# A change to a kernel

A Trainium2 kernel in Tile. Each change is traced through the code before it is run; then its result is given, and at the end why.

## The inputs

From the reference program:

~~~python
D_MODEL = 1024
BATCH = 1
SEQ = 256
DEPTH = 1
HEAD_DIM = 64
FOX_HEADS = 8
NSA_HEADS = 8
NSA_KV_GROUPS = 2
NSA_HPG = NSA_HEADS // NSA_KV_GROUPS
FOX_WIDTH = FOX_HEADS * HEAD_DIM
NSA_WIDTH = NSA_HEADS * HEAD_DIM
NSA_KV_WIDTH = NSA_KV_GROUPS * HEAD_DIM
CMP_BLOCK = 32
CMP_STRIDE = 16
SEL_BLOCK = 64
SEL_TOPN = 16
WINDOW = 512
FOX_Q_BLOCK = 128
NSA_Q_BLOCK = 64
REL_BUCKETS = 32
REL_MAX_DIST = 128
N_EXPERTS = 32
TOP_K = 4
D_EXPERT = D_MODEL
SWIGLU_LIMIT = 7.0
SWIGLU_ALPHA = 1.702
MOE_BLOCK = 256
RMS_EPS = 1e-6
NEG = -1e30
BIG = 1e9
IN_SIZES = (FOX_WIDTH, FOX_WIDTH, FOX_WIDTH, FOX_HEADS, NSA_WIDTH,
            NSA_KV_WIDTH, NSA_KV_WIDTH, NSA_KV_WIDTH, NSA_KV_WIDTH, NSA_KV_WIDTH, NSA_KV_WIDTH,
            3 * NSA_HEADS, D_MODEL, D_MODEL)
IN_WIDTH = sum(IN_SIZES)
kernel_name = "hybrid_fox_nsa_moe_block"
_drawn_inputs = setup_inputs
def setup_inputs(seed: int = 0) -> dict:
    key = jax.random.key(seed)
    ks = jax.random.split(key, 32)
    f32 = jnp.float32
    L, D, E, F = DEPTH, D_MODEL, N_EXPERTS, D_EXPERT
    def nrm(k, shape, s):
        return jax.random.normal(k, shape, f32) * s
    return {
        "x": nrm(ks[0], (BATCH, SEQ, D), 1.0),
        "c": nrm(ks[1], (BATCH, D), 1.0),
        "w_ada": nrm(ks[2], (L, D, 6 * D), 0.5 * D ** -0.5),
        "b_ada": nrm(ks[3], (L, 6 * D), 0.02),
        "g_mix_pre": 1.0 + nrm(ks[4], (L, D), 0.05),
        "g_mix_post": 1.0 + nrm(ks[5], (L, D), 0.05),
        "w_in": nrm(ks[6], (L, D, IN_WIDTH), D ** -0.5),
        "b_forget": jax.random.uniform(ks[7], (L, FOX_HEADS), f32, 3.0, 6.0),
        "pe_k": nrm(ks[8], (L, CMP_BLOCK, HEAD_DIM), 0.5),
        "pe_v": nrm(ks[9], (L, CMP_BLOCK, HEAD_DIM), 0.5),
        "w_cmp_k": nrm(ks[10], (L, CMP_BLOCK * HEAD_DIM, HEAD_DIM), (CMP_BLOCK * HEAD_DIM) ** -0.5),
        "w_cmp_v": nrm(ks[11], (L, CMP_BLOCK * HEAD_DIM, HEAD_DIM), (CMP_BLOCK * HEAD_DIM) ** -0.5),
        "w_fox_proj": nrm(ks[12], (L, FOX_WIDTH, D), FOX_WIDTH ** -0.5),
        "w_nsa_proj": nrm(ks[13], (L, NSA_WIDTH, D), NSA_WIDTH ** -0.5),
        "w_mix_out": nrm(ks[14], (L, D, D), D ** -0.5),
        "rel_bias": nrm(ks[15], (REL_BUCKETS, NSA_HEADS), 0.5),
        "g_ffn_pre": 1.0 + nrm(ks[16], (L, D), 0.05),
        "g_ffn_post": 1.0 + nrm(ks[17], (L, D), 0.05),
        "w_router": nrm(ks[18], (L, D, E), D ** -0.5),
        "b_router": nrm(ks[19], (L, E), 0.01),
        "w_gate": nrm(ks[20], (L, E, D, F), D ** -0.5),
        "b_gate": nrm(ks[21], (L, E, F), 0.01),
        "w_up": nrm(ks[22], (L, E, D, F), D ** -0.5),
        "b_up": nrm(ks[23], (L, E, F), 0.01),
        "w_down": nrm(ks[24], (L, E, F, D), F ** -0.5),
        "b_down": nrm(ks[25], (L, E, D), 0.01),
    }
def setup_inputs(seed=0):
    import zlib
    import numpy as np
    out = dict(_drawn_inputs(seed))
    spreads = {}
    factors = {'pe_k': 8.0,
     'g_ffn_post': 4.176,
     'b_router': 3.065,
     'b_gate': 8.0,
     'b_up': 8.0,
     'b_down': 8.0}
    for name, (base, spread) in spreads.items():
        noise = np.random.default_rng([zlib.crc32(name.encode()), seed]).standard_normal(out[name].shape)
        drawn = base * np.exp(spread * noise) if base else spread * noise
        out[name] = __import__('jax').numpy.asarray(drawn.astype(out[name].dtype))
    for name, factor in factors.items():
        out[name] = (out[name] * factor).astype(out[name].dtype)
    return out
~~~

## The kernel

This version passes the check below. Parts that the changes do not touch are left out, as marked.

~~~python
import math
from contextlib import ExitStack
import numpy as np
import concourse.bass as bass
import concourse.tile as tile
from concourse import mybir
from concourse._compat import with_exitstack
F32 = mybir.dt.float32
F32R = mybir.dt.float32r
BF = mybir.dt.bfloat16
I32 = mybir.dt.int32
U32 = mybir.dt.uint32
AF = mybir.ActivationFunctionType
OP = mybir.AluOpType
AX = mybir.AxisListType
ET = mybir.EngineType
S, D = 256, 1024
KT = D // 128
NE, TOPK = 32, 4
# ... lines 20 to 23 left out
SL = 32
C_ID, C_IOTA, C_SLOT, C_ES, C_NP = 0, 128, 256, 259, 291
# ... lines 26 to 28 left out
def shape_constants():
    c = np.zeros((128, C_NP), np.float32)
    f = np.zeros((128, C_NF), np.float32)
    p = np.arange(128)
    c[:, C_ID:C_ID + 128] = np.eye(128)
    f[:, C_U:C_U + 128] = p[:, None] <= p[None, :]
    f[:, C_CM + 128:C_CM + 256] = np.where(p[None, :] <= p[:, None], 0.0, NEG)
    c[:, C_IOTA:C_IOTA + 128] = p[None, :] + 1
    f[:, C_BD:C_BD + 8] = (p[:, None] // 16) == np.arange(8)[None, :]
# ... lines 38 to 44 stand in the diff
    f[:, C_FL:C_FL + 128] = np.eye(128)[::-1]
    b = np.zeros((32, 768), np.float32)
    dist = 255 - np.arange(384)
    n = np.maximum(dist, 0)
    large = 16 + (np.log(np.maximum(n, 1).astype(np.float32) / np.float32(16.0))
                  / np.float32(math.log(MAXDIST / 16)) * np.float32(16.0)).astype(np.int32)
    bucket = np.where(n < 16, n, np.minimum(large, NBUCKET - 1))
    ok = dist >= 0
    b[bucket[ok], np.arange(384)[ok]] = 1.0
    b[:8, 384:] = np.where(ok, 0.0, NEG)[None, :]
    return np.concatenate([c, f], 1), b
@with_exitstack
def block_kernel(ctx: ExitStack, tc: tile.TileContext, consts_d, buck_d, params_d, relb_d, x_d, xT_d, wada_d, win1_d, win2_d, win3_d,
                 wc_d, wfox_d, wnsa_d, wmix_d, wr_d, bias_d, wg_d, wu_d, wd_d, out_d):
    nc = tc.nc
    PS = bass.MemoryType.PSUM
    pers = ctx.enter_context(tc.tile_pool(name="pers", bufs=1, side="left"))
    pz = ctx.enter_context(tc.tile_pool(name="two", bufs=1, side="left"))
    A_BUFS, B_BUFS, C_BUFS, SPLITS = 7, 5, 3, 3
    poolA = ctx.enter_context(tc.tile_pool(name="strA", bufs=A_BUFS, side="left"))
    ring = [(poolA, "wa")] * A_BUFS
    ring_pos = [0]
    def stream(src, cut=False):
        pool, tag = ring[ring_pos[0] % len(ring)]
        ring_pos[0] += 1
        t = pool.tile([128, 2048], F32, name=tag, tag=tag, **({"bufs": SPLITS} if tag == "sp" else {}))
        n, cols = src.shape[1], src.shape[2]
# ... lines 72 to 81 left out
    fa = frA.enter_context(tc.tile_pool(name="frA", bufs=1, side="right"))
# ... lines 83 to 85 left out
    fb = frB.enter_context(tc.tile_pool(name="frB", bufs=1, side="right"))
# ... lines 87 to 96 left out
    def load_ada(v, qs=range(4)):
        for q in qs:
            ada_w[v, q] = stream(tile_of(wada_d[4 * v + q], 2))
    ada_w = {}
    buck = fb.tile([32, 768], F32, name="buck", tag="L3p", bufs=2)
# ... lines 102 to 105 left out
    for q in range(4):
        load_ada(1, (q,))
        load_ada(0, (q,))
        w = stream(tile_of(win1_d[q], 2))
        first_w.append((w[:, :, :288], w[:, :, 288:], stream(tile_of(win2_d[q], 2))))
    cstF = fa.tile([128, C_NF], F32, name="cstF")
    ucum = cstF[:, C_U:C_U + 128]
    def ps_pj(name="pj"):
        return pp.tile([128, 512], F32, name=name, tag="pj", bufs=2)
    def ps_s(name="sS"):
        return pp.tile([128, 2, 512], F32, name=name, tag="sS", bufs=2)
    def ps_t(name="pT"):
        return pp.tile([128, 512], F32, name=name, tag="pT", bufs=1)
    def ps_o(name="pO"):
        return pp.tile([128, 512], F32, name=name, tag="pO", bufs=1)
    small = pers
    def rsqrt(v, name):
        w = pers.tile([128, 4], F32, name=name)
        wi = w.bitcast(I32)
        nc.vector.tensor_scalar(w[:, 0:1], v[:, 0:1], 1.0 / D, EPS, op0=OP.mult, op1=OP.add)
        nc.vector.scalar_tensor_tensor(w[:, 0:1], v[:, 1:2], 1.0 / D, w[:, 0:1], op0=OP.mult, op1=OP.add)
# ... lines 127 to 130 left out
        for _ in range(3):
            nc.vector.tensor_scalar(t, w[:, 0:1], y, y, op0=OP.mult, op1=OP.mult)
            nc.vector.tensor_scalar(y, t, 1.5, y, op0=OP.add, op1=OP.mult)
        return y
    def square_sum(src, scr, ss):
# ... lines 136 to 142 stand in the diff
    for b in range(2):
        ps = ps_pj("cbp")
        for j in range(4):
            nc.tensor.transpose(ps[:, j * 128:(j + 1) * 128], scol[:, 4 * b + j:4 * b + j + 1].to_broadcast([128, 128]), ident)
        (nc.vector.tensor_copy if b else nc.scalar.copy)(cb_[:, b * 512:(b + 1) * 512], ps)
    xn = fc.tile([128, 4, D], F32, name="xn", tag="mg")
    xn = [xn[:, i, :] for i in range(2)]
    ss = pers.tile([128, 2, 2], F32, name="xss")
# ... lines 151 to 158 left out
    rrev = fb.tile([8, 384], F32, name="rrev", tag="p0", bufs=2)
# ... lines 160 to 162 left out
    adaT = pers.tile([128, 48], F32, name="adaT")
    def ada(v, qs=range(4)):
        for q in qs:
            for r in range(2):
                n = 8 * v + 2 * q + r
                w = ada_w[v, q][:, r, :]
                nc.vector.tensor_tensor_reduce(out=w, in0=w, in1=cb_, scale=1.0,
# ... lines 170 to 176 stand in the diff
        blk_w[BLK[i]] = [stream(tile_of(win3_d[2 * i + h], 4)) for h in range(2)]
    nc.sync.dma_start(cstF, consts_d[:, C_NP:])
    btr = stream(bass.AP(tensor=scr.tensor, offset=scr.offset, ap=[[1, 128], [384, 8], [1, 256]]))
    wc = stream(wc_d.rearrange("p (r d) -> p r d", r=32))
    wck, wcv = wc[:, 0:16, :], wc[:, 16:32, :]
    bb = pers.tile([96, 3, D], BF, name="bb")
    es3 = pers.tile([96, 32], BF, name="es3")
    nc.gpsimd.tensor_copy(es3, cst[:96, C_ES:C_ES + 32])
    bsrc = [stream(tile_of(bias_d[:, 0:2 * D], 2)), stream(tile_of(bias_d[:, 2 * D:], 1))]
    for m in range(3):
        bs = bsrc[m // 2][:96, m % 2, :]
        nc.gpsimd.tensor_copy(bb[:, m, :], bs)
        for g in (1, 2, 2):
            r = slice(32 * g, 32 * g + 32)
            nc.gpsimd.tensor_tensor(bs[r, :], bs[r, :], bb[r, m, :], op=OP.subtract)
            nc.gpsimd.tensor_copy(bb[r, m, :], bs[r, :])
    wr = fa.tile([128, KT, 32], F32, name="wr")
    nc.sync.dma_start(wr, wr_d.rearrange("p (k e) -> p k e", k=KT))
    hhi = pz.tile([128, KT, S], F32R, name="hhi", tag="hzh")
    hlo = pz.tile([128, KT, S], F32R, name="hlo", tag="hzl")
    def split(w, n, cols):
        t = pz.tile([128, 2, 1024], F32R, name="wsp", tag="sp", bufs=SPLITS)
# ... lines 199 to 201 left out
        nc.scalar.copy(hv, w)
        nc.vector.tensor_tensor(lv, w, hv.bitcast(F32), op=OP.subtract)
        return hv, lv
    def mm_T(ps, q, hv, lv):
        for k2 in range(2):
            kt = 2 * q + k2
            for ct in range(4):
                o = ps[ct // 2][:, (ct % 2) * 256:(ct % 2 + 1) * 256]
                c = slice(ct * 128, (ct + 1) * 128)
                nc.tensor.matmul(o, hv[:, k2, c], hhi[:, kt, :], start=(kt == 0 and ct % 2 == 0), stop=False,
                                 skip_group_check=True)
                nc.tensor.matmul(o, hv[:, k2, c], hlo[:, kt, :], start=False, stop=False, skip_group_check=True)
                nc.tensor.matmul(o, lv[:, k2, c], hhi[:, kt, :], start=False, stop=(kt == KT - 1),
                                 skip_group_check=True)
# ... lines 216 to 227 left out
        ps = [ps_pj("pjT") for _ in range(2)]
# ... lines 229 to 233 left out
        ps = [ps_pj("pjN") for _ in range(2)]
# ... lines 235 to 348 left out
        def f(b, ps):
            nc.scalar.mul(dst[:, 2 * b:2 * b + 2, :], ps, 0.125)
        return f
    def ev_copy(dst):
        def f(b, ps):
            nc.vector.tensor_copy(dst[:, 2 * b:2 * b + 2, :], ps)
# ... lines 355 to 376 left out
    nc.vector.tensor_reduce(mc, lc, axis=AX.X, op=OP.max)
    nc.vector.tensor_tensor(lc, lc, mc[:, :, None].to_broadcast([128, 16, 16]), op=OP.subtract)
    nc.scalar.activation(lc, lc, AF.Exp)
    nc.vector.tensor_reduce(mc, lc, axis=AX.X, op=OP.add)
# ... lines 381 to 422 left out
    def attend(L, v, ops, first, last):
# ... lines 424 to 427 left out
        p0 = fb.tile([128, 2, 256], F32, name="p0", tag="p0", bufs=2)
# ... lines 429 to 434 left out
        for g in range(2):
            nc.tensor.matmul(ops[64 * g:64 * g + 64, 0:256], v(g, 0), p0[:, g, :], start=first, stop=False,
                             skip_group_check=True)
        for g in range(2):
            nc.tensor.matmul(ops[64 * g:64 * g + 64, 128:256], v(g, 1), p1[:, g, :], start=False, stop=last,
                             skip_group_check=True)
# ... lines 441 to 443 left out
    def nsa_pair(j):
        ops = ps_o("nO")
        nc.tensor.matmul(ops[:, :S], vbd[:, 2 * j:2 * j + 2, :].rearrange("p g d -> p (g d)"), pcT, start=True, stop=False,
                         skip_group_check=True)
# ... lines 448 to 454 left out
    def fox_pair(j):
        def decay(sps):
            for g in range(2):
                h = 2 * j + g
                for i, o, n in ((1, 0, 256), (0, 256, 128)):
                    nc.tensor.matmul(sps[:, g, o:o + n], hsn[:, h:h + 1].to_broadcast([128, 128]), XC[:, 0:n],
                                     start=False, stop=False, skip_group_check=True)
                    nc.tensor.matmul(sps[:, g, o:o + n], XC[:, i * 128:(i + 1) * 128],
                                     hs[:, h:h + 1].to_broadcast([128, n]), start=False, stop=True,
                                     skip_group_check=True)
# ... lines 465 to 471 left out
    def ev_mg(c):
        def f(b, ps):
            (nc.scalar.copy if b else nc.vector.tensor_copy)(mg[:, 4 * c + 2 * b:4 * c + 2 * b + 2, :], ps)
# ... lines 475 to 478 left out
    load_ada(2)
    load_blk(4)
    load_ada(4)
    load_blk(5)
    load_ada(3)
    load_blk(6)
    xT = stream(tile_of(xT_d, KT))
# ... lines 486 to 489 left out
    def ev_fv(i, ps):
        (nc.scalar.copy if i else nc.vector.tensor_copy)(vf[:, i, :], ps)
    proj_N(blk_w["fv"], ev_fv)
    nsa_pair(3)
    for c in range(4):
        fox_pair(c)
        proj_T(blk_w[("mf0", "mf1", "mn0", "mn1")[c]], ev_mg(c))
        if c < 3:
            ada((2, 4, 3)[c])
    frB.close()
    poolB = ctx.enter_context(tc.tile_pool(name="strB", bufs=B_BUFS, side="left", reuse_waits="tile"))
# ... lines 501 to 503 left out
        return tile_of(w[k0 // 2], 2)
    w_fox = [stream(rows_src(wfox_d, 2 * a, 2)) for a in range(2)]
    w_nsa = [stream(rows_src(wnsa_d, 2 * a, 2)) for a in range(2)]
    w_mix = [stream(rows_src(wmix_d, 2 * a, 2)) for a in range(4)]
    nc.scalar.activation(mg[:, 0:8, :], mg[:, 0:8, :], AF.Sigmoid)
# ... lines 509 to 515 stand in the diff
    nc.vector.tensor_tensor(a2, a2, par[:, P_GFPRE:P_GFPRE + 8], op=OP.mult)
    G1 = fa.tile([128, D], F32, name="G1")
    for b in range(2):
        pt = ps_t("gT")
        for k in range(4):
            nc.tensor.transpose(pt[:, k * 128:(k + 1) * 128],
                                gp1[:, 4 * b + k:4 * b + k + 1].to_broadcast([128, 128]), ident)
        nc.scalar.copy(G1[:, b * 512:(b + 1) * 512], pt)
    zt = {}
    for half in range(2):
        for br, ws in (("f", w_fox), ("n", w_nsa)):
            ps = ps_s("oP")
            for a in range(2):
                hv, lv = split(ws[a][:, :, half * 512:(half + 1) * 512], 2, 512)
                for k2 in range(2):
                    j = 2 * a + k2
                    for ct in range(4):
                        o = ps[:, ct // 2, (ct % 2) * 256:(ct % 2 + 1) * 256]
                        c = slice(ct * 128, (ct + 1) * 128)
                        nc.tensor.matmul(o, hv[:, k2, c], y_hi[br][:, j, :], start=(j == 0 and ct % 2 == 0), stop=False,
                                         skip_group_check=True)
                        nc.tensor.matmul(o, hv[:, k2, c], y_lo[br][:, j, :], start=False, stop=False,
                                         skip_group_check=True)
                        nc.tensor.matmul(o, lv[:, k2, c], y_hi[br][:, j, :], start=False, stop=(j == 3),
                                         skip_group_check=True)
            for b in range(2):
# ... lines 542 to 545 left out
                else:
                    nc.vector.tensor_tensor(mg[:, 8 + n0:10 + n0, :], src, mg[:, 8 + n0:10 + n0, :], op=OP.mult)
                    nc.vector.tensor_tensor(mg[:, n0:n0 + 2, :], mg[:, n0:n0 + 2, :], mg[:, 8 + n0:10 + n0, :], op=OP.add)
                    nc.scalar.copy(zhi[:, n0:n0 + 2, :], mg[:, n0:n0 + 2, :])
                    nc.vector.tensor_tensor(zlo[:, n0:n0 + 2, :], mg[:, n0:n0 + 2, :], zhi.bitcast(F32)[:, n0:n0 + 2, :],
                                            op=OP.subtract)
    wr2 = fa.tile([128, KT, 32], F32, name="wr2")
    nc.vector.tensor_tensor(wr2, wr, a2[:, :, None].to_broadcast([128, KT, 32]), op=OP.mult)
    prc = ps_t("rc")
    for kk in range(2):
        for g in range(4):
# ... lines 557 to 567 stand in the diff
        for g in range(4):
            nc.tensor.transpose(pt[:, g * 128:(g + 1) * 128], src[:, g * 128:(g + 1) * 128], ident)
        nc.scalar.copy(buf, pt)
        for g in range(4):
            nc.tensor.matmul(acc[32 * g:32 * g + 32, i * 128:(i + 1) * 128], wr2[:, 4 * h + g, :],
                             buf[:, g * 128:(g + 1) * 128], start=(h == 0 and i == 0), stop=(h == 1),
                             skip_group_check=True, tile_position=(0, 32 * g))
    def gather_groups(acc, pool, name):
        rpart = pool.tile([128, S], F32, name=name)
        nc.scalar.copy(rpart, acc[:, :S])
# ... lines 578 to 582 left out
    frD = ctx.enter_context(ExitStack())
    fd = frD.enter_context(tc.tile_pool(name="frD", bufs=1, side="right", reuse_waits="tile"))
    prx = ps_t("rX")
    for h in range(2):
# ... lines 587 to 593 stand in the diff
    poolC = ctx.enter_context(tc.tile_pool(name="strC", bufs=C_BUFS, side="left", reuse_waits="tile"))
    frE = ctx.enter_context(ExitStack())
    fe = frE.enter_context(tc.tile_pool(name="frE", bufs=1, side="right", reuse_waits="tile"))
    mx = [ps_s("mix") for _ in range(2)]
    mgs = [fe.tile([128, 2, 512], F32, name=f"mgs{h}") for h in range(2)]
    ss = pers.tile([128, 2, 2], F32, name="mss")
    prm = ps_t("rM")
    for h in range(2):
        parts = {}
        for a, i in [(0, 0), (0, 1), (1, 0), (1, 1), (2, 0), (3, 0), (2, 1), (3, 1)]:
# ... lines 604 to 606 left out
            with ExitStack() as order:
                if (a, i) == (2, 1):
                    order.enter_context(tc.issue_after(last.ins))
                for k2 in range(2):
                    kt = 2 * a + k2
                    t = slice(i * 128, (i + 1) * 128)
                    nc.tensor.matmul(mx[i][:, h, :], zhi[:, kt, t], hv[:, k2, :], start=(kt == 0), stop=False)
                    nc.tensor.matmul(mx[i][:, h, :], zlo[:, kt, t], hv[:, k2, :], start=False, stop=False)
                    last = nc.tensor.matmul(mx[i][:, h, :], zhi[:, kt, t], lv[:, k2, :], start=False,
                                            stop=(kt == KT - 1))
# ... lines 617 to 619 left out
        for i in range(2):
            route(mgs[h][:, i, :], h, i, fe.tile([128, 512], F32, name="mTc", tag="mTc", bufs=2), prm)
    r1 = [rsqrt(ss[:, i], f"mrs{i}") for i in range(2)]
    prl = gather_groups(prm, fe, "rMp")
    ss2 = pers.tile([128, 2, 2], F32, name="yss")
    for i in range(2):
        for b in range(2):
            c = slice(b * 512, (b + 1) * 512)
            nc.vector.scalar_tensor_tensor(xt[:, i, c], mgs[b][:, i, :], r1[i], xt[:, i, c], op0=OP.mult, op1=OP.add)
            square_sum(xt[:, i, c], ps_pj("sq"), ss2[:, i, b:b + 1])
    for i in range(2):
# ... lines 631 to 637 stand in the diff
    i8 = pers.tile([128, 2, 8], U32, name="i8")
    for i in range(2):
        nc.vector.max(v8[:, i, :], lg[:, i, :])
        nc.vector.max_index(i8[:, i, :], v8[:, i, :], lg[:, i, :])
# ... lines 642 to 649 stand in the diff
    nc.vector.tensor_reduce(M, oh, axis=AX.X, op=OP.add)
    nc.vector.tensor_copy(Mb, M)
    ub = fe.tile([128, 2, 128], BF, name="ub")
    nc.vector.tensor_copy(ub[:, 0, :], ucum)
    nc.vector.tensor_copy(ub[:, 1, :], ones)
    pq = ps_t("pq")
    nc.tensor.matmul(pq[:, 0:32], ub[:, 0, :], Mb[:, 0, :], start=True, stop=True)
    nc.tensor.matmul(pq[:, 32:64], ub[:, 1, :], Mb[:, 0, :], start=True, stop=False)
    nc.tensor.matmul(pq[:, 32:64], ub[:, 0, :], Mb[:, 1, :], start=False, stop=True)
    nc.tensor.matmul(pq[:, 64:96], ub[:, 1, :], Mb[:, 0, :], start=True, stop=False)
    nc.tensor.matmul(pq[:, 64:96], ub[:, 1, :], Mb[:, 1, :], start=False, stop=True)
    pos = pers.tile([128, 2, 32], F32, name="pos")
# ... lines 662 to 667 stand in the diff
    nc.vector.tensor_copy(cmax, cmaxf)
    frE.close()
    frA.close()
    frP.close()
# ... lines 672 to 674 left out
    mo = ctx.enter_context(tc.tile_pool(name="moe", bufs=1, side="right", reuse_waits="tile"))
    pm = ctx.enter_context(tc.tile_pool(name="psM", bufs=1, space=PS))
    res = {}
    def new_yacc():
        res["y"] = pz.tile([128, 2, D], F32, name="yacc", tag="hzh")
        nc.gpsimd.memset(res["y"], 0.0)
    def ps_w(name="pw"):
        return pm.tile([128, 512], F32, name=name, tag="pw", bufs=4)
    def ps_x(name="px"):
        return pm.tile([128, 512], F32, name=name, tag="px", bufs=2)
    def ps_c(name="pcc"):
        return pm.tile([128, 512], F32, name=name, tag="pcc", bufs=2)
    def gather(ohs, xg):
        n = ohs.shape[2]
        for b in range(2):
            ps = ps_x("gx")
            for k in range(4):
                kt = 4 * b + k
                for i in range(2):
                    pe = nc.tensor.matmul(ps[:, k * n:(k + 1) * n], xt[:, i, kt * 128:(kt + 1) * 128], ohs[:, i],
                                          start=(i == 0), stop=(i == 1))
            for k in range(4):
                kt = 4 * b + k
                src = ps[:, k * n:(k + 1) * n]
                if k % 2:
                    act_ = nc.scalar.activation(xg[:, kt, :], src, AF.Identity, bias=SH2[:, kt:kt + 1],
                                                scale=a2[:, kt:kt + 1])
                else:
                    dve = nc.vector.tensor_scalar(xg[:, kt, :], src, a2[:, kt:kt + 1], SH2[:, kt:kt + 1], op0=OP.mult,
                                                  op1=OP.add)
        return pe, act_, dve
    def glu(gps, act):
        n = act.shape[1]
        nc.vector.tensor_scalar(act, gps, LIMIT, None, op0=OP.min)
        sgm = mo.tile([128, 512], F32, name="sgm", tag="sgm")[:, :n]
        nc.scalar.activation(sgm, act, AF.Sigmoid, scale=ALPHA)
        nc.vector.tensor_tensor(act, act, sgm, op=OP.mult)
    def lift(ups, act):
        nc.vector.tensor_scalar(ups, ups, -LIMIT, LIMIT, op0=OP.max, op1=OP.min)
        nc.vector.scalar_tensor_tensor(act, ups, 1.0, act, op0=OP.add, op1=OP.mult)
    def weigh(dps, wsl, hi, lo):
        nc.scalar.activation(hi, dps, AF.Copy, scale=wsl)
        nc.vector.scalar_tensor_tensor(lo, dps, wsl, hi.bitcast(F32), op0=OP.mult, op1=OP.subtract)
    def add_slots(ps, ys, st, i, h, start, stop):
        for n in range(2):
            nc.tensor.matmul(ps, st[:, i * 128:(i + 1) * 128], ys[n][:, h * 512:(h + 1) * 512],
                             start=(start and n == 0), stop=(stop and n == 1))
    def combine(ys, st):
        for i in range(2):
            for h in range(2):
                cps = ps_c("cc")
                add_slots(cps, ys, st, i, h, True, True)
                dst = res["y"][:, i, h * 512:(h + 1) * 512]
                nc.vector.tensor_tensor(dst, cps, dst, op=OP.add)
    def slots(st, e, n, col, shift):
        pb_ = ps_x("pb")
        k = 128 // n
        for d in range(n):
            nc.tensor.matmul(pb_[d * k:(d + 1) * k, :], es3[:, e + d:e + d + 1].to_broadcast([96, k]), rw, start=True,
                             stop=True, skip_group_check=True, tile_position=(0, d * k))
        src = pb_[:, 0:S]
        ids = cst[:, C_SLOT + col:C_SLOT + col + 1]
        if shift:
# ... lines 738 to 744 stand in the diff
        return wsl
    def onehot(oh, e, first, n):
        for i in range(2):
            src = pos[:, i, e:e + 1]
            if first:
                pc_ = mo.tile([128, 1], F32, name="posc", tag="posc", bufs=2)
                nc.vector.tensor_scalar(pc_, src, -float(first), None, op0=OP.add)
                src = pc_
            nc.vector.tensor_scalar(oh[:, i, :], iota1[:, :n], src, r2[i], op0=OP.is_equal, op1=OP.mult)
    def turn(act, aT):
        n = act.shape[1]
        pt = ps_x("aTp")
        for b in range(n // 128):
# ... lines 758 to 772 stand in the diff
                             start=True, stop=False)
        for kt in range(KT):
            rows = w(kt)
# ... lines 776 to 789 stand in the diff
        t = pz.tile([128, 2, D], F32, name="w" + tag, tag=tag)
# ... lines 791 to 870 stand in the diff
                t = mo.tile([128, D], F32, name="wrow", tag="xg")
                nc.sync.dma_start(t, w[e][kt // 2][:, kt % 2 * D:(kt % 2 + 1) * D])
                return t
            return f
        with tc.If(nc.values_load(cmax, min_val=0, max_val=S) > 128, preferred_fallthrough_block=False):
            for e in range(NE):
                r_e = nc.values_load(cnt[0:1, e:e + 1], min_val=0, max_val=S)
                with tc.If(r_e > 128, preferred_fallthrough_block=False):
                    o1 = mo.tile([128, 2, 128], F32, name="oh1", tag="oh1")
                    onehot(o1, e, 128, 128)
                    x1 = big("xg1").rearrange("p (k s) -> p k s", k=KT)
                    a = pz.tile([128, 2, D], F32, name="acto", tag="hzl")[:, 0, :]
                    gather(o1, x1)
                    ps = [ps_w() for _ in range(2)]
                    products_128(ps, e, 0, lambda kt: x1[:, kt, :], rows_of(wg_d, e))
                    for h in range(2):
                        glu(ps[h], a[:, h * 512:(h + 1) * 512])
                    ps = [ps_w() for _ in range(2)]
                    products_128(ps, e, 1, lambda kt: x1[:, kt, :], rows_of(wu_d, e))
                    for h in range(2):
                        lift(ps[h], a[:, h * 512:(h + 1) * 512])
                    aT = big("aT")
                    for h in range(2):
                        turn(a[:, h * 512:(h + 1) * 512], aT[:, h * 512:(h + 1) * 512])
                    ps = [ps_w() for _ in range(2)]
                    products_128(ps, e, 2, lambda kt: aT[:, kt * 128:(kt + 1) * 128], rows_of(wd_d, e))
                    st = new_st()
                    wsl = slots(st, e, 1, 2, 128)
                    ys = new_ys()
# ... lines 900 to 906 stand in the diff
    nc.scalar.activation(s4, e4, AF.Sigmoid, scale=-1.0)
    nc.scalar.activation(e4, e4, AF.Sigmoid)
    nc.vector.reciprocal(s4, s4)
    nc.vector.tensor_tensor(e4, e4, s4, op=OP.mult)
    den = pers.tile([128, 2], F32, name="den")
# ... lines 912 to 918 stand in the diff
                                f8[:, i, None, 0:4].to_broadcast([128, 32, 4]), op=OP.is_equal)
        nc.vector.tensor_tensor(oh[:, i], oh[:, i], e4[:, i, None, :].to_broadcast([128, 32, 4]), op=OP.mult)
    nc.vector.tensor_reduce(W[:, :, 0, :], oh, axis=AX.X, op=OP.add)
    for g in (1, 2):
        nc.vector.tensor_copy(W[:, :, g, :], W[:, :, 0, :])
    pqt = ps_x("pqT")
    for i in range(2):
        nc.tensor.transpose(pqt[:32, i * 128:(i + 1) * 128], pos[:, i, :], ident)
        nc.tensor.transpose(pqt[:96, S + i * 128:S + (i + 1) * 128], W[:, i, :, :].rearrange("p g e -> p (g e)"), ident)
    rw = mo.tile([96, 2 * S], BF, name="rw")
    nc.gpsimd.memset(rw, 0.0)
    nc.vector.tensor_copy(rw[:32, 0:S], pqt[:32, 0:S])
    wT = mo.tile([96, S], F32, name="wT", tag="sgm")
    nc.vector.tensor_copy(wT, pqt[:96, S:2 * S])
    nc.vector.tensor_copy(rw[:, S:2 * S], wT)
    for g in (1, 2, 2):
        r = slice(32 * g, 32 * g + 32)
# ... lines 936 to 950 stand in the diff
                for k in range(4):
# ... lines 952 to 988 stand in the diff
    ys = split_slots(y4, wsl4)
    for (i, h), ps in sorted(total.items(), key=lambda x: x[0][1]):
        add_slots(ps, ys, st4, i, h, False, True)
    ss = pers.tile([128, 2, 2], F32, name="oss")
    yg = [poolA.tile([128, D], F32, name="yg", tag="wa") for i in range(2)]
    for i in range(2):
        sq = poolA.tile([128, D], F32, name="osq", tag="wa")
        for h in range(2):
            c = slice(h * 512, (h + 1) * 512)
# ... lines 998 to 1000 left out
    for i in range(2):
        for h in range(2):
            c = slice(h * 512, (h + 1) * 512)
            nc.vector.scalar_tensor_tensor(xt[:, i, c], yg[i][:, c], r[i], xt[:, i, c], op0=OP.mult, op1=OP.add)
            nc.sync.dma_start(out_d[i * 128:(i + 1) * 128, c], xt[:, i, c])
def kernel(**inputs):
    import concourse.bacc as _bacc
    from concourse.bass_utils import run_bass_kernel_spmd as _run
    a = {k: np.asarray(v) for k, v in inputs.items()}
    f = lambda n: np.ascontiguousarray(a[n][0])
    col = lambda v: np.ascontiguousarray(v.reshape(-1, 128).T)
    rep = lambda v: np.broadcast_to(v.reshape(1, -1), (128, v.size))
    def pe(v):
        w = v.reshape(16, 2, 64).transpose(2, 1, 0).reshape(64, 32)
        return np.concatenate([w, w], 0)
    c, b = shape_constants()
    params = np.concatenate([col(a["c"][0]), col(a["b_ada"][0]), col(a["g_mix_pre"][0]), col(a["g_mix_post"][0]),
                             col(a["g_ffn_pre"][0]), col(a["g_ffn_post"][0]), pe(a["pe_k"][0]), pe(a["pe_v"][0]),
# ... lines 1019 to 1036 left out
    arrays = {
# ... lines 1038 to 1044 left out
        "biases": np.tile(np.concatenate([a["b_gate"][0], a["b_up"][0], a["b_down"][0]], 1), (4, 1)),
# ... lines 1046 to 1058 left out
~~~

## The check

Each version is built for the chip and then run in the instruction-level simulator with its race detector on. The run must end, and the outputs must be finite and agree with the reference within bounds. A version can fail by a data race, a semaphore race, a deadlock, NaN or inf, wrong values, a read of memory that it has not written, or a refusal by the build. The simulator fills memory that was never written with NaN and refuses most reads of bytes that still belong to an earlier tile. Tile gives a tile its slot at its first write; tiles of one tag take their slots in the order in which the code first writes them, while other ready work may be reordered; a deadlock over slots is found when the kernel is built.

## Change 1, to the kernel above

~~~diff
--- before.py
+++ after.py
@@ -38,7 +38,7 @@
     f[:, C_RV] = p >= 31
     f[:, C_RV + 1] = 1.0
     c[:, C_SLOT] = p % 32 + 1
-    c[:, C_SLOT + 1] = np.where(p < 128 - SL, p + SL + 1, -1)
+    c[:, C_SLOT + 1] = p % 32 + SL + 1
     c[:, C_SLOT + 2] = p + 1
     f[:, C_HS:C_HS + 8] = ((p[:, None] % 32) == np.arange(8)[None, :]) & (p[:, None] < 96)
     c[:, C_ES:C_ES + 32] = (p[:, None] % 32) == np.arange(32)[None, :]
@@ -136,7 +136,7 @@
         nc.scalar.activation(scr, src, AF.Square, accum_out=ss)
     ones = fa.tile([128, 128], F32, name="ones")
     nc.gpsimd.memset(ones, 1.0)
-    scol = pers.tile([128, 8], F32, name="scol")
+    scol = fa.tile([128, 8], F32, name="scol")
     nc.scalar.activation(scol, par[:, P_C:P_C + 8], AF.Sigmoid)
     nc.vector.tensor_tensor(scol, par[:, P_C:P_C + 8], scol, op=OP.mult)
     cb_ = pers.tile([128, D], F32, name="cbc")
@@ -170,7 +170,7 @@
                                                scalar=par[:, P_BADA + n:P_BADA + n + 1], op0=OP.mult, op1=OP.add,
                                                accum_out=adaT[:, n:n + 1])
     SH1, SC1, GA1, SH2, SC2, GA2 = (adaT[:, 8 * i:8 * i + 8] for i in range(6))
-    a1 = pers.tile([128, KT], F32, name="a1")
+    a1 = fa.tile([128, KT], F32, name="a1")
     BLK = ["fk", "fq", "fv", "mf0", "mf1", "mn0", "mn1"]
     blk_w = {}
     def load_blk(i):
@@ -509,7 +509,7 @@
     nc.scalar.activation(mg[:, 8:16, :], mg[:, 8:16, :], AF.Sigmoid)
     zhi = pz.tile([128, KT, S], F32R, name="zhi", tag="hzh")
     zlo = pz.tile([128, KT, S], F32R, name="zlo", tag="hzl")
-    gp1 = pers.tile([128, KT], F32, name="gp1")
+    gp1 = fa.tile([128, KT], F32, name="gp1")
     nc.vector.tensor_tensor(gp1, GA1, par[:, P_GPOST:P_GPOST + 8], op=OP.mult)
     a2 = pers.tile([128, KT], F32, name="a2")
     nc.vector.tensor_scalar(a2, SC2, 1.0, None, op0=OP.add)
@@ -557,11 +557,11 @@
             kt = 4 * kk + g
             nc.tensor.matmul(prc[32 * g:32 * g + 32, 0:1], wr[:, kt, :], SH2[:, kt:kt + 1], start=(kk == 0),
                              stop=(kk == 1), tile_position=(0, 32 * g))
-    rcs = pers.tile([128, 1], F32, name="rcs")
+    rcs = fa.tile([128, 1], F32, name="rcs")
     nc.vector.tensor_copy(rcs, prc[:, 0:1])
     prc = ps_t("rc2")
     nc.tensor.matmul(prc[:, 0:32], rcs.to_broadcast([128, 128]), cst[:, C_ES:C_ES + 32], start=True, stop=True)
-    rcb = pers.tile([128, 32], F32, name="rcb")
+    rcb = fa.tile([128, 32], F32, name="rcb")
     nc.vector.tensor_tensor(rcb, prc[:, 0:32], par[:, P_BR:P_BR + 32], op=OP.add)
     def route(src, h, i, buf, acc):
         pt = ps_pj("nT")
@@ -587,7 +587,7 @@
         for g in range(4):
             nc.tensor.matmul(prx[32 * g:32 * g + 32, :S], wr2[:, 4 * h + g, :], xT[:, 4 * h + g, :], start=(h == 0),
                              stop=(h == 1), tile_position=(0, 32 * g))
-    xlg = pers.tile([128, 2, 32], F32, name="xlg")
+    xlg = fa.tile([128, 2, 32], F32, name="xlg")
     nc.vector.tensor_copy(xlg.rearrange("p i e -> p (i e)"), gather_groups(prx, fd, "rXp")[:, 0:64])
     frD.close()
     frC.close()
@@ -631,7 +631,7 @@
         nc.vector.scalar_tensor_tensor(xlg[:, i, :], prl[:, i * 32:i * 32 + 32], r1[i], xlg[:, i, :], op0=OP.mult,
                                        op1=OP.add)
     r2 = [rsqrt(ss2[:, i], f"yrs{i}") for i in range(2)]
-    lg = pers.tile([128, 2, 32], F32, name="lg")
+    lg = fe.tile([128, 2, 32], F32, name="lg")
     for i in range(2):
         nc.vector.scalar_tensor_tensor(lg[:, i, :], xlg[:, i, :], r2[i], rcb, op0=OP.mult, op1=OP.add)
     v8 = pers.tile([128, 2, 8], F32, name="v8")
@@ -642,8 +642,8 @@
     f8 = pers.tile([128, 2, 8], F32, name="f8")
     nc.vector.tensor_scalar(f8, i8, 1.0, None, op0=OP.add)
     oh = fe.tile([128, 2, 32, 4], F32, name="oh")
-    M = pers.tile([128, 2, 32], F32, name="M")
-    Mb = pers.tile([128, 2, 32], BF, name="Mb")
+    M = fe.tile([128, 2, 32], F32, name="M")
+    Mb = fe.tile([128, 2, 32], BF, name="Mb")
     for i in range(2):
         nc.vector.tensor_tensor(oh[:, i], cst[:, C_IOTA:C_IOTA + 32][:, :, None].to_broadcast([128, 32, 4]),
                                 f8[:, i, None, 0:4].to_broadcast([128, 32, 4]), op=OP.is_equal)
@@ -662,6 +662,10 @@
     nc.vector.tensor_tensor(pos, pq[:, :64].rearrange("p (i e) -> p i e", i=2), M, op=OP.mult)
     cnt = pers.tile([1, 32], I32, name="cnt")
     nc.vector.tensor_copy(cnt, pq[0:1, 64:96])
+    gmaxf = pers.tile([1, NE // 4], F32, name="gmaxf")
+    nc.vector.tensor_reduce(gmaxf, pq[0:1, 64:96].rearrange("p (g d) -> p g d", d=4), axis=AX.X, op=OP.max)
+    gmax = pers.tile([1, NE // 4], I32, name="gmax")
+    nc.vector.tensor_copy(gmax, gmaxf)
     cmaxf = pers.tile([1, 1], F32, name="cmaxf")
     nc.vector.tensor_reduce(cmaxf, pq[0:1, 64:96], axis=AX.X, op=OP.max)
     cmax = pers.tile([1, 1], I32, name="cmax")
@@ -738,7 +742,7 @@
             nc.vector.tensor_scalar(st, src, -float(shift), ids, op0=OP.add, op1=OP.is_equal)
         else:
             nc.vector.tensor_scalar(st, src, ids, None, op0=OP.is_equal)
-        wsl = mo.tile([128, 1], F32, name="wsl", tag=f"wsl{n}")
+        wsl = mo.tile([128, 1], F32, name="wsl", tag=f"wsl{n}_{col}")
         wst = mo.tile([128, S], F32, name="wst", tag="sgm")
         nc.vector.tensor_tensor_reduce(out=wst, in0=st.bitcast(F32), in1=pb_[:, S:2 * S], scale=1.0, scalar=0.0,
                                        op0=OP.mult, op1=OP.add, accum_out=wsl)
@@ -758,15 +762,16 @@
             nc.tensor.transpose(pt[:, b * 128:(b + 1) * 128], act[:, b * 128:(b + 1) * 128], ident)
         nc.scalar.copy(aT[:, 0:n], pt[:, 0:n])
     Q = D // 4
-    def products(ps, e, m, lhs, w):
-        for r in range(4):
-            nc.tensor.matmul(ps[r * SL:(r + 1) * SL, :Q], es3[:, e:e + 1].to_broadcast([96, SL]),
-                             bb[:, m, r * Q:(r + 1) * Q], start=True, stop=False, skip_group_check=True,
-                             tile_position=(0, r * SL))
+    def products(ps, e, m, lhs, w, reps):
+        M, N = 128 // reps, D // reps
+        for r in range(reps):
+            nc.tensor.matmul(ps[r * M:(r + 1) * M, :N], es3[:, e:e + 1].to_broadcast([96, M]),
+                             bb[:, m, r * N:(r + 1) * N], start=True, stop=False, skip_group_check=True,
+                             tile_position=(0, r * M))
         for kt in range(KT):
-            for r in range(4):
-                nc.tensor.matmul(ps[r * SL:(r + 1) * SL, :Q], lhs(kt), w[kt // 2][:, kt % 2, r * Q:(r + 1) * Q],
-                                 start=False, stop=(kt == KT - 1), skip_group_check=True, tile_position=(0, r * SL))
+            for r in range(reps):
+                nc.tensor.matmul(ps[r * M:(r + 1) * M, :N], lhs(kt), w[kt // 2][:, kt % 2, r * N:(r + 1) * N],
+                                 start=False, stop=(kt == KT - 1), skip_group_check=True, tile_position=(0, r * M))
     def products_128(ps, e, m, lhs, w):
         for h in range(2):
             nc.tensor.matmul(ps[h], es3[:, e:e + 1].to_broadcast([96, 128]), bb[:, m, h * 512:(h + 1) * 512],
@@ -776,14 +781,14 @@
             for h in range(2):
                 nc.tensor.matmul(ps[h], lhs(kt), rows[:, h * 512:(h + 1) * 512], start=False, stop=(kt == KT - 1))
     engs = [ET.PE, ET.Activation, ET.DVE]
-    xg, rv, act, wts = {}, {}, {}, {}
+    xg, rv, gv = {}, {}, {}
     def load_w(w, e):
         if (w.name, e) in ahead:
             return ahead.pop((w.name, e))
         return [stream(rows_src(w[e], 2 * a, 2), cut=w is wd_d and e == NE - 1 and a == 3) for a in range(4)]
     first = [stream(rows_src(wg_d[0], 2 * a, 2)) for a in (2, 3)]
     ahead = {}
-    for w, e in ((wu_d, 0), (wg_d, 1), (wu_d, 1), (wd_d, 0)):
+    for w, e in ((wu_d, 0), (wd_d, 0), (wg_d, 1), (wu_d, 1)):
         ahead[w.name, e] = load_w(w, e)
     two = []
     for a, tag in enumerate(("hzh", "hzl")):
@@ -791,80 +796,67 @@
         nc.sync.dma_start(t, rows_src(wg_d[0], 2 * a, 2))
         two.append(t)
     ahead[wg_d.name, 0] = two + first
-    def gather4(e):
-        o4 = mo.tile([128, 2, 128], F32, name="oh1", tag="oh1")
-        for d in range(4):
-            onehot(o4[:, :, d * SL:(d + 1) * SL], e + d, 0, SL)
-        x4 = mo.tile([128, KT, 128], F32, name="xg4", tag="xg")
-        last = gather(o4, x4)
+    def gather_pair(e):
+        o2 = mo.tile([128, 2, 128], F32, name="oh1", tag="oh1")
+        for d in range(2):
+            onehot(o2[:, :, d * 2 * SL:(d + 1) * 2 * SL], e + d, 0, 2 * SL)
+        x2 = mo.tile([128, KT, 128], F32, name="xg2", tag="xg")
+        last = gather(o2, x2)
         with ExitStack() as order:
             for ins in last:
                 order.enter_context(tc.issue_after(ins.ins))
-            for d in range(4):
-                xg[e + d] = x4[:, :, d * SL:(d + 1) * SL]
+            for d in range(2):
+                xg[e + d] = x2[:, :, d * 2 * SL:(d + 1) * 2 * SL]
                 rv[e + d] = nc.values_load(cnt[0:1, e + d:e + d + 1], engines=engs)
+            if e % 4 == 0:
+                gv[e // 4] = nc.values_load(gmax[0:1, e // 4:e // 4 + 1], engines=engs)
     def big(name):
         return mo.tile([128, D], F32, name=name, tag="big")
     def new_ys():
         t = pz.tile([128, 2, D], F32R, name="ys", tag="hzl")
         return [t[:, n, :] for n in range(2)]
-    def new_st(tag="st"):
+    def new_st(tag="oh1"):
         return mo.tile([128, S], F32R, name="st", tag=tag)
-    def rest(e, f):
-        with tc.If(rv[e] > SL, preferred_fallthrough_block=False):
-            f(1)
+    def longer(e, second, rest):
+        with tc.If(rv[e] > SL, preferred_fallthrough_block=True):
+            second()
             with tc.If(rv[e] > 2 * SL, preferred_fallthrough_block=False):
-                f(2)
-                with tc.If(rv[e] > 3 * SL, preferred_fallthrough_block=False):
-                    f(3)
-    def gate(e, x, w, a):
+                rest()
+    def lhs_of(x):
+        return lambda kt: x[:, kt, :]
+    def lhs_turned(aT, reps):
+        n = D // reps
+        av = aT[:, 0:n].rearrange("p (b r s) -> p b r s", b=n // 128, r=reps)
+        return lambda kt: av[:, kt % (n // 128), kt // (n // 128), :]
+    def gate(e, x, w, a, reps=4):
         ps = ps_w()
-        products(ps, e, 0, lambda kt: x[:, kt, :], w)
-        glu(ps[:, :Q], a)
-    def up(e, x, w, a):
+        products(ps, e, 0, lhs_of(x), w, reps)
+        for c in range(0, D // reps, Q):
+            glu(ps[:, c:c + Q], a[:, c:c + Q])
+    def up(e, x, w, a, reps=4):
         ps = ps_w()
-        products(ps, e, 1, lambda kt: x[:, kt, :], w)
-        lift(ps[:, :Q], a)
-    def down(e, a, w, y, p0):
-        aT = mo.tile([128, Q], F32, name="aT", tag="aT", bufs=2)
+        products(ps, e, 1, lhs_of(x), w, reps)
+        lift(ps[:, :D // reps], a)
+    def down(e, a, w, y, reps=4):
+        n, k = D // reps, 128 // reps
+        aT = mo.tile([128, n], F32, name="aT", tag="aT" if reps == 4 else "big")
         turn(a, aT)
-        av = aT.rearrange("p (b r s) -> p b r s", b=2, r=4)
         ps = ps_w()
-        products(ps, e, 2, lambda kt: av[:, kt % 2, kt // 2, :], w)
-        for r in range(4):
-            (nc.scalar.copy if r % 2 else nc.vector.tensor_copy)(y[p0:p0 + SL, r * Q:(r + 1) * Q],
-                                                                 ps[r * SL:(r + 1) * SL, :Q])
+        products(ps, e, 2, lhs_turned(aT, reps), w, reps)
+        if y is None:
+            y = big("y3")
+        for r in range(reps):
+            (nc.scalar.copy if r % 2 else nc.vector.tensor_copy)(y[0:k, r * n:(r + 1) * n],
+                                                                 ps[r * k:(r + 1) * k, :n])
+        return y
     def split_slots(y, wsl):
         ys = new_ys()
+        n = y.shape[0]
+        ys = [v[:n] for v in ys]
         for h in range(2):
             c = slice(h * 512, (h + 1) * 512)
-            weigh(y[:, c], wsl, ys[0][:, c], ys[1][:, c])
+            weigh(y[:, c], wsl[:n], ys[0][:, c], ys[1][:, c])
         return ys
-    def rest_front(e, wg, wu):
-        a3 = mo.tile([128, 3, Q], F32, name="act3", tag="act3")
-        xr = mo.tile([128, KT, 96], F32, name="xr", tag="big")
-        def f(c):
-            if c == 1:
-                o3 = mo.tile([128, 2, 96], F32, name="oh3", tag="oh1")
-                onehot(o3, e, SL, 96)
-                gather(o3, xr)
-            x, a = xr[:, :, (c - 1) * SL:c * SL], a3[:, c - 1, :]
-            gate(e, x, wg, a)
-            up(e, x, wu, a)
-        rest(e, f)
-        return a3
-    def rest_back(e, a3, wd):
-        with tc.If(rv[e] > SL, preferred_fallthrough_block=False):
-            y = big("y3")
-            nc.vector.memset(y, 0.0)
-            st = new_st()
-            wsl = slots(st, e, 1, 1, 0)
-            down(e, a3[:, 0, :], wd, y, 0)
-            with tc.If(rv[e] > 2 * SL, preferred_fallthrough_block=False):
-                down(e, a3[:, 1, :], wd, y, SL)
-                with tc.If(rv[e] > 3 * SL, preferred_fallthrough_block=False):
-                    down(e, a3[:, 2, :], wd, y, 2 * SL)
-            combine(split_slots(y, wsl), st)
     def overflow():
         def rows_of(w, e):
             def f(kt):
@@ -900,7 +892,7 @@
                     for h in range(2):
                         weigh(ps[h], wsl, ys[0][:, h * 512:(h + 1) * 512], ys[1][:, h * 512:(h + 1) * 512])
                     combine(ys, st)
-    gather4(0)
+    gather_pair(0)
     e4 = pers.tile([128, 2, 4], F32, name="e4")
     s4 = pers.tile([128, 2, 4], F32, name="s4")
     nc.vector.tensor_tensor(e4, v8[:, :, 0:4], v8[:, :, 0:1].to_broadcast([128, 2, 4]), op=OP.subtract)
@@ -912,7 +904,7 @@
     nc.vector.tensor_reduce(den, e4, axis=AX.X, op=OP.add)
     nc.vector.reciprocal(den, den)
     nc.vector.tensor_tensor(e4, e4, den[:, :, None].to_broadcast([128, 2, 4]), op=OP.mult)
-    W = mo.tile([128, 2, 3, 32], F32, name="W", tag="act3")
+    W = mo.tile([128, 2, 3, 32], F32, name="W", tag="act2")
     oh = mo.tile([128, 2, 32, 4], F32, name="ohW", tag="oh1")
     for i in range(2):
         nc.vector.tensor_tensor(oh[:, i], cst[:, C_IOTA:C_IOTA + 32][:, :, None].to_broadcast([128, 32, 4]),
@@ -936,15 +928,41 @@
         nc.vector.tensor_tensor(wT[r, :], wT[r, :], rw[r, S:2 * S], op=OP.subtract)
         nc.vector.tensor_copy(rw[r, S:2 * S], wT[r, :])
     gp2 = pers.tile([128, KT], F32, name="gp2")
-    done, wu = None, {}
-    for e in range(NE + 1):
+    y4 = mo.tile([128, D], F32, name="y4")
+    y4b = mo.tile([128, D], F32, name="y4b")
+    nc.gpsimd.memset(y4b, 0.0)
+    done = None
+    for e in range(NE):
+        g, q = e // 4, e % 4
+        rows = slice(SL * q, SL * q + SL)
         if NE - 10 < e < NE - 1 and e % 2 == 0:
-            q = (e - NE + 8) // 2
-            load_ada(5, (q,))
-            ada(5, (q,))
+            load_ada(5, ((e - NE + 8) // 2,))
+            ada(5, ((e - NE + 8) // 2,))
         if e == NE - 1:
             nc.vector.tensor_tensor(gp2, GA2, par[:, P_GFPOST:P_GFPOST + 8], op=OP.mult)
-        if e == NE:
+        w = load_w(wg_d, e)
+        a, a1, a2_ = (mo.tile([128, n], F32, name=nm, tag=nm) for nm, n in (("act", Q), ("act1", Q), ("act2", 2 * Q)))
+        x, xr = xg[e], mo.tile([128, KT, 2 * SL], F32, name="xr", tag="big")
+        gate(e, x[:, :, 0:SL], w, a)
+        if e == 0:
+            new_yacc()
+        def gate_rest():
+            o3 = mo.tile([128, 2, 2 * SL], F32, name="oh3", tag="oh1")
+            onehot(o3, e, 2 * SL, 2 * SL)
+            gather(o3, xr)
+            gate(e, xr, w, a2_, 2)
+        longer(e, lambda: gate(e, x[:, :, SL:2 * SL], w, a1), gate_rest)
+        w = load_w(wu_d, e)
+        up(e, x[:, :, 0:SL], w, a)
+        if done is not None:
+            combine(*done)
+            done = None
+        longer(e, lambda: up(e, x[:, :, SL:2 * SL], w, a1), lambda: up(e, xr, w, a2_, 2))
+        if e % 2 == 1 and e + 1 < NE:
+            gather_pair(e + 1)
+        w = load_w(wd_d, e)
+        if e == NE - 1:
+            overflow()
             G2 = mo.tile([128, D], F32, name="G2", tag="xg")
             for b in range(2):
                 pt = ps_x("gT2")
@@ -952,37 +970,23 @@
                     nc.tensor.transpose(pt[:, k * 128:(k + 1) * 128],
                                         gp2[:, 4 * b + k:4 * b + k + 1].to_broadcast([128, 128]), ident)
                 nc.scalar.copy(G2[:, b * 512:(b + 1) * 512], pt)
-        if e < NE:
-            wg = load_w(wg_d, e)
-            a = mo.tile([128, Q], F32, name="act", tag="act", bufs=2)
-            gate(e, xg[e], wg, a)
-            if e == 0:
-                new_yacc()
-            if done is not None:
-                combine(*done)
-                done = None
-            wu = load_w(wu_d, e)
-            up(e, xg[e], wu, a)
-            if e % 4 == 3 and e + 1 < NE:
-                gather4(e + 1)
-            act[e] = a
-        if e:
-            w = load_w(wd_d, e - 1)
-            if e == NE - 1:
-                ahead[wd_d.name, e] = load_w(wd_d, e)
-                overflow()
-            p = e - 1
-            if p % 4 == 0:
-                y4 = mo.tile([128, D], F32, name="y4", tag="y4")
-            if p % 4 == 1:
-                st4 = new_st("st4")
-                wsl4 = slots(st4, p - 1, 4, 0, 0)
-            down(p, act[p], w, y4, SL * (p % 4))
-            rest_back(p, act3, w)
-            if p % 4 == 3 and p < NE - 1:
+        if q == 0:
+            st4 = new_st("st4")
+            wsl4 = slots(st4, e, 4, 0, 0)
+        down(e, a, w, y4[rows])
+        def down_rest():
+            y = down(e, a2_, w, None, 2)
+            st = new_st()
+            wsl = slots(st, e, 1, 2, 2 * SL)
+            combine(split_slots(y[0:2 * SL], wsl), st[0:2 * SL])
+        longer(e, lambda: down(e, a1, w, y4b[rows]), down_rest)
+        if q == 3:
+            with tc.If(gv[g] > SL, preferred_fallthrough_block=True):
+                st = new_st()
+                wsl = slots(st, e - 3, 4, 1, 0)
+                combine(split_slots(y4b, wsl), st)
+            if e < NE - 1:
                 done = split_slots(y4, wsl4), st4
-        if e < NE:
-            act3 = rest_front(e, wg, wu)
     total = {(i, h): (ps_w if h else ps_c)("tot") for i in range(2) for h in range(2)}
     for (i, h), ps in total.items():
         nc.tensor.matmul(ps, ident, res["y"][:, i, h * 512:(h + 1) * 512], start=True, stop=False)
~~~

### Trace

1. Hunks in order.
 - Constant column `C_SLOT + 1` becomes `p % 32 + SL + 1`.
 - `scol`, `a1`, `gp1`, `rcs`, `rcb` and `xlg` move from `pers` to `fa`; `lg`, `M` and `Mb` move to `fe`.
 - `gmaxf` and `gmax` are new, reduced from `pq`.
 - The `wsl` tag gains the column.
 - `products` takes `reps`. The `ahead` order becomes wu0, wd0, wg1, wu1.
 - `gather4` becomes `gather_pair` with 64 slots per expert, plus `gv`.
 - `new_st` takes tag `oh1`. `rest*` becomes `longer`, and `down` returns `y`.
 - `W` takes tag `act2`. `y4` and `y4b` are allocated once. The loop handles gate, up and down of one expert per trip.

2. Moved tiles: is any read after its pool closes? `scol`, `a1`, `gp1` and `rcs` feed early stages. `rcb` and `xlg` are last read by the `lg` instruction, `lg` by `max_index`, `Mb` by the `pq` matmuls and `M` by `nc.vector.tensor_tensor(pos, ...)`. All precede `frE.close()` and `frA.close()` in the printed lines. The loop rebinds `a1`, but the second-layer scale read by `gather` is `a2`, and the new tile is called `a2_`, so that scale survives.

3. `gmaxf`: `pq[0:1, 64:96]` viewed as [1, 8, 4] and reduced along X gives [1, 8]. It is a VectorE read of PSUM with one tensor input, and the copy to I32 mirrors `cmax`. Element g is the largest count of experts 4g..4g+3.

4. Space, per partition.
 - In `mo`, the old tags were act 2x1 KiB, act3 3, aT 2x1, y4 4, st 1: 12 KiB. The new ones are act 1, act1 1, act2 2, aT 1, y4 4, y4b 4: 13 KiB. `big`, `xg`, `oh1`, `st4` and `sgm` keep their sizes. One extra `wsl` tag pads to 32 bytes.
 - `pers` loses, padded to 32 bytes, 4x32 + 128 + 3x256 + 128 = 1152 bytes, and gains 64.
 - The MoE phase therefore changes by 1024 + 32 + 64 - 1152 = -32 bytes. The `fe` phase grows by at most 64 bytes; its total cannot be formed from the printed lines.

5. `gather_pair(0)`: `o2[:, :, 0:64]` gets expert 0, 64:128 expert 1, with `iota1[:, :64]`. `gather` has n = 128, so 4 x 128 columns fill one bank, as before. Calls come at e = 1, 3, ..., 29 for the next pair, and the e = 31 call is cut by `e + 1 < NE`. Does the overwritten `xg` slot still have readers? At odd e the last readers of both halves are the two `up` calls of that trip, both written before `gather_pair(e + 1)`. `rv` for each expert is loaded before its trip. `gv[g]` is loaded in `gather_pair(4g)` and used at e = 4g + 3.

6. `products` with reps 2: M = 64, N = 512. The outputs are `ps[0:64, :512]` and `ps[64:128, :512]`, one bank of 2 KiB. The two `start=True` matmuls cover quadrants 0-1 and 2-3, so neither clears the other's bits; the Trainium skill's PSUM page makes the cleared region the bank times the written quadrants. The column tiles are 0 and 64, matching the output partitions. With reps 4 it is the old code with M = 32, N = 256.

7. `lhs_turned` with reps 2: act row r*64+s holds hidden column r*512+f. After four 128x128 transposes, column b*128 + r*64 + s of `aT` is hidden index r*512 + b*128 + f. For kt = 5 the view picks b = 1, r = 1: 512 + 128 = 640 = 5*128. Correct. The copies back put rows r*64.. into `y[0:64, r*512:...]`; each has one input and a legal start partition.

8. Slots.
 - Column 0 gives positions 1..32 per expert band, column 1 gives 33..64. The second gate uses `x[:, :, SL:2*SL]`, iota 33..64, so they agree. Column 2 with shift 64 matches pos - 64 = p + 1; rows 0..63 are positions 65..128, which is what `onehot(o3, e, 64, 64)` gathers.
 - `split_slots(y[0:64], wsl)` and `st[0:64]` touch only written rows. `overflow` takes positions above 128.

9. `y4b` holds stale rows for an expert with at most 32 tokens. Are they added? That expert's positions never equal 33..64, so its `st` rows and its `wsl` are 0, and the stale rows are finite because of `nc.gpsimd.memset(y4b, 0.0)` and later real values. Their product is zero. `y4` has all four bands written by unconditional `down` before `split_slots`.

10. Trip e = 0: `w` is `two + first`, with `two[0]` in slot `hzh`. `new_yacc()` is written before the conditional second gate, which still reads `two[0]`. Does the memset overwrite it or deadlock? The yacc tile gets its slot at the memset, after the release of `two[0]`, which depends on all accessors, including those inside the If. Nothing in the gate or up of expert 0 reads `res["y"]`; its first reader is `down_rest`'s `combine`. So no cycle exists: other ready work may go ahead of the memset, and GpSimd is not needed inside that If. The prior version wrote its memset before conditional reads of the same `wg` too. `two[1]` in `hzl` is followed by `ys`, first written only in the down stage.

11. Weight ring. The printed buffers are 7 + 5 + 3 plus `sp` 3 = 18, and the queued tiles are first 2 + 4x4 = 18. Consumption is now wg0, wu0, wd0, wg1, wu1, the new `ahead` order. At e = 1 `load_w(wd_d, 1)` reuses slots of `first` and `wu0`, both read wholly within e = 0. Ring extension lines are left out. Ada tiles at e = 24, 26, 28, 30 are consumed at once, and quarters 0..3 finish before `gp2` at e = 31.

12. One-slot tags.
 - `oh1`: o2, ohW, o3, st and overflow's tiles; each is last read before the next is written. In `down_rest` `st` is consumed by `combine` before the gv block's `st`.
 - `big`: xr is live from gate to up, then aT, then y3, created after the products read aT. `hzl`: `done`'s `ys` is read by `combine` in the next trip's up stage, before that trip's `down_rest`.
 - `st4`: the old one is read by that same `combine`, before q == 0 writes a new one. The final group's `st4` and `wsl4` stay; `wsl4_1` and `wsl1_2` are separate tags, so the conditional slots do not displace `wsl4_0`.
 - `aT` and `act` with one buffer merely serialise.

13. Conditional engines: `gate_rest`, `down_rest` and the gv block use TensorE, ScalarE and VectorE, exactly `engs`. `a1`, `xr` and `a2_` are written under the same conditions as their reads. At e = 31 `overflow` runs after the gathers and ups, with `xg` and `big` free, and G2 then takes `xg`.

14. Weighing: no fault was reached. The riskiest access is the memset of `yacc` over `hzh` while expert 0's conditional gate still needs `two[0]`. It closes on release after all accessors and on `new_yacc()` having no reader before `down_rest`. The remaining doubt is space in the `fe` phase and left-out lines. The forecast is a pass.

Verdict before the run: it passes the check (chance of passing: 82 in 100).

### Result

The version passed the check. It also gave the right result on a Trainium2 chip.

## Why change 1 passed

A near version deadlocked:

~~~text
DeadlockException: Deadlock detected!
Tile wsl_4564 (needed by I-4556, BassTileConditionalBlock from kernel.py::984) is waiting for a slot of tag 'wsl4' of pool 'moe' (bufs=1); all of that tag's slots are held by wsl_3057.
Tile wc_5203 (needed by I-5204, InstDMACopy from kernel.py::77) is waiting for a slot of tag 'wc' (without tag= or offset=, a tile's tag is its name) of pool 'strC' (bufs=3); all of that tag's slots are held by wc_4593, wc_5199, wc_5201.
[cut]
~~~

From that version to this one:

~~~diff
--- before.py
+++ after.py
@@ -743,5 +743,5 @@
         else:
             nc.vector.tensor_scalar(st, src, ids, None, op0=OP.is_equal)
-        wsl = mo.tile([128, 1], F32, name="wsl", tag=f"wsl{n}")
+        wsl = mo.tile([128, 1], F32, name="wsl", tag=f"wsl{n}_{col}")
         wst = mo.tile([128, S], F32, name="wst", tag="sgm")
         nc.vector.tensor_tensor_reduce(out=wst, in0=st.bitcast(F32), in1=pb_[:, S:2 * S], scale=1.0, scalar=0.0,
~~~

The place most easily broken is the one-buffer `wsl` tag. `wsl4 = slots(st4, e, 4, 0, 0)` writes a tile when q is 0, and `done = split_slots(y4, wsl4), st4` still needs it in the q 3 trip. Before that read, the block under `gv[g] > SL` calls `slots(st, e - 3, 4, 1, 0)`, also with n = 4.

With ``tag=f"wsl{n}"`` both tiles would use tag `wsl4`. The second waits for the slot, while the first cannot be released until a reader that the code places after the block and that cannot go ahead of it: that reader writes a new `ys` tile of tag `hzl`, and the block first writes its own `ys` tile of that tag. ``tag=f"wsl{n}_{col}"`` gives `wsl4_0` and `wsl4_1`, so neither waits for the other.

The near version differs only in that line. Its message says wsl_4564, needed by a conditional block at line 984, waits on tag `wsl4` (bufs=1), held by wsl_3057. Counted from the last hunk's header, which starts the new file at line 970, line 984 is `with tc.If(gv[g] > SL, ...)`, so wsl_4564 is the column 1 tile; the only n = 4 call outside that block makes the column 0 tile, which is wsl_3057. The `wc` wait is likely a consequence, as its link is cut.

The rule, that a tile needing a one-slot tag waits until the holder is released, comes from the message and the code. The old loop made only one n = 4 call per group in the printed lines. The build found the deadlock, so that version gives no program for a chip.

The trace in hindsight. The forecast was right. Step 12 decided it: the "separate tags" for `wsl4_0` and `wsl4_1` close the collision. Step 14 instead named the yacc memset as riskiest; the pass shows that this memset does not deadlock the build.

Step 5 is false where it says "the last readers of both halves are the two `up` calls of that trip": at odd e those calls read expert e's half only, and expert e-1's half was last read in trip e-1. Its conclusion stands.

Recounted, the 18 ring tiles and the -32 bytes hold. Step 11's slot reuse rested on left-out ring lines, and the `fe` total could not be formed; the pass settles that space sufficed.

To carry over. When a helper that allocates from a one-buffer tag gains a second call inside a conditional block, check whether the tile from its first call is still read after that block, and whether the tag tells the two calls apart.
